# A change to a kernel

A Trainium2 kernel in raw Bass. Each change is traced through the code before it is run; then its result is given, and at the end why.

## The inputs

From the reference program:

~~~python
D_MODEL = 1024
BATCH = 1
SEQ = 256
DEPTH = 2
GRID_W = 64
CTX_LEN = 256
N_MIXERS = 2
N_GLA_LAYERS = (DEPTH + 1) // 2
N_MLA_LAYERS = DEPTH // 2
EPS = 1e-6
GLA_HEADS = 4
GLA_DK = D_MODEL // 2 // GLA_HEADS
GLA_DV = D_MODEL // GLA_HEADS
GLA_GATE_RANK = 16
GLA_GATE_NORMALIZER = 16.0
GLA_CHUNK = 64
GLA_IN = 2 * GLA_HEADS * GLA_DK + 2 * GLA_HEADS * GLA_DV
MLA_HEADS = 8
MLA_NOPE = 128
MLA_ROPE = 64
MLA_QK = MLA_NOPE + MLA_ROPE
MLA_V = 128
MLA_Q_RANK = 384
MLA_KV_RANK = 256
MLA_DOWN = MLA_Q_RANK + MLA_KV_RANK + MLA_ROPE
ROPE_THETA = 10000.0
ROPE_FREQS = MLA_ROPE // 4
Q_BLOCK = 128
D_FF = 2816
CONV_W = 3
DEPTH_2 = 1
HEAD_DIM = 64
ATTN_HEADS = 8
ATTN_W = ATTN_HEADS * HEAD_DIM
CONV_W_2 = 256
MEM_HEADS = 4
MEM_W = MEM_HEADS * HEAD_DIM
MIX_W = ATTN_W + CONV_W_2 + MEM_W
N_MEM = 256
DILATED_PATTERNS = ((128, 1), (512, 4), (2048, 16))
ROPE_THETA_2 = 500000.0
ROT_DIM = HEAD_DIM // 4
CONV_K = 31
FFN_CONV_K = 3
NORM_EPS = 1e-6
NEG_INF = -1e30
def setup_inputs(seed=0):
    out = dict(first_inputs(seed))
    for name, value in second_inputs(seed + 1).items():
        if name != "x":
            out[name + "_2"] = value
    return out
def setup_inputs(seed=0):
    import zlib
    import numpy as np
    out = dict(_drawn_inputs(seed))
    spreads = {}
    factors = {'gla_gate_b': 5.015,
     'gla_out_norm': 5.1,
     'mla_q_lora_norm': 8.0,
     'mla_kv_lora_norm': 8.0,
     'mla_q_norm': 8.0,
     'mla_k_norm': 8.0,
     'ffn_conv_b': 6.059,
     'mix_norm_g_2': 7.408,
     'mem_norm_g_2': 8.0,
     'q_norm_g_2': 8.0,
     'k_norm_g_2': 8.0,
     'mq_norm_g_2': 8.0,
     'mk_norm_g_2': 8.0,
     'conv_dw_b_2': 4.762,
     'conv_ln_g_2': 7.767,
     'conv_ln_b_2': 8.0,
     'ffn_norm_g_2': 3.95,
     'ffn_dw_b_2': 4.129}
    for name, (base, spread) in spreads.items():
        noise = np.random.default_rng([zlib.crc32(name.encode()), seed]).standard_normal(out[name].shape)
        drawn = base * np.exp(spread * noise) if base else spread * noise
        out[name] = __import__('jax').numpy.asarray(drawn.astype(out[name].dtype))
    for name, factor in factors.items():
        out[name] = (out[name] * factor).astype(out[name].dtype)
    return out
~~~

## The kernel

This version passes the check below. Parts that the changes do not touch are left out, as marked.

~~~python
from contextlib import ExitStack
import numpy as np
import concourse.bass as bass
from concourse import mybir
F32 = mybir.dt.float32
F32R = mybir.dt.float32r
I32 = mybir.dt.int32
U32 = mybir.dt.uint32
ACT = mybir.ActivationFunctionType
ALU = mybir.AluOpType
AX_X = mybir.AxisListType.X
P = 128
D = 1024
KD = D // P
T = 256
TT = 2 * T
EPS = 1e-6
RING = 4
FF_T = 2816 // P
CH = 64
NCH = TT // CH
GH, MH, AH, MEMH = 4, 8, 8, 4
# ... lines 23 to 32 left out
START = {}
# ... lines 34 to 42 left out
PARAMS = [("c", 16), ("b_ada0", 96), ("b_ada1", 96), ("g_mix0", 16), ("g_mix1", 16), ("g_ffn0", 16), ("g_ffn1", 16),
          ("gate_b", 8), ("g_out", 2), ("g_ql", 3), ("g_kvl", 2), ("g_qn", 1), ("g_qr", 1), ("g_kn", 1), ("g_kr", 1)]
PARAMS += [(f"cw{f}_{t}", 44) for f in range(3) for t in range(3)] + [(f"cb{f}", 44) for f in range(3)]
PARAMS += [("g_smix", 8), ("g_mem", 8), ("g_sq", 1), ("g_sk", 1), ("g_smq", 1), ("g_smk", 1),
# ... lines 47 to 52 stand in the diff
    PCOL[_name] = NPARAM
    NPARAM += _count
CONSTS = [("ident", 128), ("ones", 128), ("blk64", 128), ("sel", 2), ("invf", 1), ("eps", 1)]
CCOL = {}
NCONST = 0
for _name, _count in CONSTS:
    CCOL[_name] = NCONST
    NCONST += _count
def build(nc, wstream, params, consts, x_in, ctx_in, mem_in, pos_in, w2_in, gla_c, mla_c, sec_c, out):
    with ExitStack() as ctx:
# ... lines 63 to 72 stand in the diff
        names += " t_tab t_sin s_ev s_vc s_glu s_qsq s_qss s_qlog s_qrstd s_qn s_sw s_rot s_mu s_xc s_csq s_cvs s_crstd s_cn s_cs s_ch"
        names += " b_s b_sb b_max b_exp b_pn b_t b_pt b_o b_oh so_x dve_step act_step slot_used hi_ready"
        for name in names.split():
# ... lines 76 to 78 left out
        def sb(stack, name, shape, dt=F32):
            return stack.enter_context(nc.sbuf_tensor(name, shape, dt))
        XT = sb(ctx, "XT", [P, KD, TT])
# ... lines 82 to 84 left out
        whi = sb(ctx, "whi", [P, RING, 1024], F32R)
        wlo = sb(ctx, "wlo", [P, RING, 1024], F32R)
# ... lines 87 to 91 left out
        amod = [sb(ctx, f"amod{L}", [P, 32]) for L in (0, 1)]
        rstd = sb(ctx, "rstd", [P, TT])
        ps = ctx.enter_context(nc.psum_tensor("ps", [P, 8, 512], F32))
        with ExitStack() as part:
            Hf0 = sb(part, "Hf0", [P, KD, TT])
# ... lines 97 to 99 left out
            glac = sb(part, "glac", [P, 2 * P + TT])
# ... lines 101 to 111 left out
        with ExitStack() as part:
# ... lines 113 to 118 left out
            sr = sb(part, "sr", [P, 2, TT])
            yf = sb(part, "yf", [P, 2, TT])
        with ExitStack() as part:
# ... lines 122 to 131 stand in the diff
            cq = sb(part, "cq", [P, 3, T])
            ckv = sb(part, "ckv", [P, 2, TT])
            kpe = sb(part, "kpe", [P, TT])
# ... lines 135 to 140 left out
            mv = sb(part, "mv", [P, 4, D])
# ... lines 142 to 150 left out
        with ExitStack() as part:
            Hf2 = sb(part, "Hf2", [P, KD, T])
# ... lines 153 to 155 left out
            secc = sb(part, "secc", [P, P + 2 * T])
# ... lines 157 to 176 left out
        ones = con[:, CCOL["ones"]:CCOL["ones"] + P]
# ... lines 178 to 187 left out
        def hi_slot(act, n, it=0, turns=0):
            r = RAW_OF[n]
            act.wait_ge(raw_in[r % RING], 16 * (r // RING + 1) + 16 * turns)
            if n >= RING:
                act.wait_ge(S["slot_used"], n - RING + 1 + it)
            nc.scalar.activation(whi[:, n % RING, :], raw[:, n % RING, :], ACT.Copy).then_inc(S["hi_ready"], 1)
# ... lines 194 to 199 left out
        def slot_products(pe, n, it, turns, hi_products, lo_products, signal=None):
            pe.wait_ge(S["hi_ready"], n + 1 + it)
            for source, products in ((whi, hi_products), (wlo, lo_products)):
                if source is wlo:
                    pe.wait_ge(raw_done[n % RING], RAW_OF[n] // RING + 1 + turns)
                for o, c0, width, stationary, other, start, stop in products:
                    w = source[:, n % RING, c0:c0 + width]
                    a, b = (w, other) if stationary else (other, w)
                    mm = nc.tensor.matmul(o, a, b, start=start, stop=stop)
            mm.then_inc(signal or S["slot_used"], 1)
        def tile_products(pe, n, it, o, c0, k0, kn_, xhi, xlo, start, stop):
            his, los = [], []
            for k in range(kn_):
                c = c0 + k * P
                his.append((o, c, P, True, xhi(k0 + k), start and k == 0, False))
                his.append((o, c, P, True, xlo(k0 + k), False, False))
                los.append((o, c, P, True, xhi(k0 + k), False, stop and k == kn_ - 1))
# ... lines 217 to 219 left out
        def column_tile(pe, n, bank, xhi, xlo, ntok, it=0, turns=0):
            his, los = tile_products(pe, n, it, ps[:, bank, 0:ntok], 0, 0, KD, xhi, xlo, True, True)
            slot_products(pe, n, it, turns, his, los)
        def first_tiles(pe, n, banks, xhi, xlo, ntok, norm):
# ... lines 224 to 238 stand in the diff
        counters = {"d": 0, "a": 0}
        def dlink(ins):
            counters["d"] += 1
            ins.then_inc(S["dve_step"], 1)
            nc.vector.wait_ge(S["dve_step"], counters["d"])
        def alink(ins):
            counters["a"] += 1
            ins.then_inc(S["act_step"], 1)
            nc.scalar.wait_ge(S["act_step"], counters["a"])
        def mod_products(pe, n, turns, bank):
            for s in range(MOD_UNIT):
                pe.wait_ge(raw_in[(n + s) % RING], 16 * ((n + s) // RING + 1) + 16 * turns)
                for k in (2 * s, 2 * s + 1):
                    g = k % 4
                    mm = nc.tensor.matmul(ps[32 * g:32 * g + 32, bank, :], cs[:, k, :], raw[:, (n + s) % RING, 512 * (k % 2):512 * (k % 2) + 512],
                                          start=k < 4, stop=k >= 4)
                mm.then_inc(raw_done[(n + s) % RING], 1)
        def mod_row(act, n, turns, u, bank):
# ... lines 257 to 261 left out
        def mod_turn(pe, u, bank):
            pe.wait_ge(S["mod_row"], u + 1)
            for j in range(4):
                mm = nc.tensor.matmul(ps[:, bank, 2 * j:2 * j + 2], modrow[:, j * P:(j + 1) * P],
                                      con[:, CCOL["sel"]:CCOL["sel"] + 2], start=True, stop=True)
            mm.then_inc(S["mod_tr"], 1)
        def mod_bias(dve, u, bank, L, in_layer):
            dve.wait_ge(S["mod_tr"], u + 1)
            if isinstance(in_layer, int):
                dst, bias = ada[L][:, 8 * in_layer:8 * in_layer + 8], pc(f"b_ada{L}", 8 * in_layer, 8)
            else:
                dst, bias = ada[L][:, bass.ds(in_layer * 8, 8)], par[:, bass.ds(in_layer * 8 + PCOL[f"b_ada{L}"], 8)]
            nc.vector.tensor_tensor(dst, ps[:, bank, 0:8], bias, ALU.add).then_inc(S["mod_out"], 1)
        def gain_scale(dve, L, n, units):
            dve.wait_ge(S["mod_out"], units)
            part_ = 1 + 3 * n
            nc.vector.scalar_tensor_tensor(amod[L][:, 16 * n:16 * n + 16], ada[L][:, 16 * part_:16 * part_ + 16], 1.0,
                                           pc(f"g_mix{L}" if n == 0 else f"g_ffn{L}", 0, 16), ALU.add, ALU.mult).then_inc(S[f"amod{L}"], 1)
        def head_pe(pe):
# ... lines 281 to 287 stand in the diff
                if u >= 1:
                    mod_turn(pe, u - 1, 2 + u - 1)
            mod_turn(pe, 3, 5)
        def head_act(act):
# ... lines 292 to 309 stand in the diff
        def log_square(dst, sums, n):
# ... lines 311 to 353 stand in the diff
            def low(k):
# ... lines 355 to 370 stand in the diff
            low(KD - 1)
        def ffn_pe(pe, f, ntok, norm):
            s0, t = START[f"up{f}"], f"f{f}"
            xhi, xlo = H(0, TT) if ntok == TT else H(T, T)
            firsts = 3 if ntok == TT else 2
            def four_tiles(i):
                for j in range(4):
                    pe.wait_ge(S[f"{t}_free"], i * 4 + j + 1)
                    if isinstance(i, int) and j < firsts:
                        if j == firsts - 1:
                            first_tiles(pe, s0, range(firsts), xhi, xlo, ntok, norm)
                    else:
                        column_tile(pe, s0 + j, j, xhi, xlo, ntok, i * 4, i * (2 if f == 0 else 1))
                    if f == 0 and j == (firsts - 1 if isinstance(i, int) else 0):
                        pe.wait_ge(S["mod_row"], i + 13)
                        mod_products(pe, RAW["mod_c0"], i * 2, 4)
                if f == 0:
                    pe.wait_ge(S["mod_out"], i + 13)
# ... lines 389 to 392 left out
            d0 = START[f"dn{f}"]
            with pe.Fori(0, 2) as i:
                for m in range(4):
                    pe.wait_ge(S[f"{t}_dn"], i * 4 + m + 1)
                    if f == 0 and m == 1:
                        pe.wait_ge(S["mod_out"], 24)
                    for part_, (k0, kn_) in enumerate(((0, 8), (8, 8), (16, 6))):
                        pe.wait_ge(S[f"{t}_pair"], 2 + k0 + kn_)
                        his, los = tile_products(pe, 0, 0, ps[:, 4 + m, 0:ntok], 0, k0, kn_,
                                                 lambda k: hidhi[:, k, 0:ntok], lambda k: hidlo[:, k, 0:ntok],
                                                 part_ == 0, part_ == 2)
                        slot_products(pe, d0 + 3 * m + part_, i * 12, i * 3, his, los)
# ... lines 405 to 412 stand in the diff
                    for ab in range(2):
                        j = 2 * pair + ab
                        act.wait_ge(S["slot_used"], i * 4 + s0 + j + 1)
                        nc.scalar.activation(u[:, j, 0:ntok], ps[:, j, 0:ntok], ACT.Identity,
                                             scale=pdyn(f"cw{f}_1", i * 4 + j), bias=pdyn(f"cb{f}", i * 4 + j)).then_inc(S[f"{t}_u"], 1)
                        if f == 0 and j == 0:
# ... lines 419 to 430 stand in the diff
        def ffn_dve(dve, f, ntok, gate):
            t = f"f{f}"
            def seg(ap, a, b):
                return ap[:, 0:ntok].rearrange("p (s t) -> p s t", t=T)[:, :, a:b]
            with dve.Fori(0, FF_T // 2) as i:
                for pair in range(2):
                    for j in (2 * pair, 2 * pair + 1):
                        dve.wait_ge(S[f"{t}_u"], i * 4 + j + 1)
                        acc, tile = u[:, j, :], ps[:, j, :]
                        nc.vector.scalar_tensor_tensor(seg(acc, 1, T), seg(tile, 0, T - 1), pdyn(f"cw{f}_0", i * 4 + j), seg(acc, 1, T),
                                                       ALU.mult, ALU.add).then_inc(S[f"{t}_c1"], 1)
                        dve.wait_ge(S[f"{t}_c1"], i * 4 + j + 1)
                        nc.vector.scalar_tensor_tensor(seg(acc, 0, T - 1), seg(tile, 1, T), pdyn(f"cw{f}_2", i * 4 + j), seg(acc, 0, T - 1),
                                                       ALU.mult, ALU.add).then_inc(S[f"{t}_free"], 1)
# ... lines 445 to 455 stand in the diff
            if f == 0:
                gain_scale(dve, 1, 0, 24)
# ... lines 458 to 472 stand in the diff
                y = ps[:, bank, (h * T if ntok == TT else 0):(h * T if ntok == TT else 0) + T]
                if gate is None:
                    ins = nc.vector.tensor_tensor(x, y, x, ALU.add)
                else:
                    L, part_ = gate
                    ins = nc.vector.scalar_tensor_tensor(x, y, ada[L][:, bass.ds(m * 2 + 16 * part_ + h, 1)], x, ALU.mult, ALU.add)
            ins.then_inc(signal, 1)
        def out_pe(pe, stage, xhi, xlo, ntok, signal, split_ready):
            s0 = START[stage]
            for s, v in split_ready:
                pe.wait_ge(s, v)
            with pe.Fori(0, 2) as i:
# ... lines 485 to 505 stand in the diff
            return ps[:, 2 * (ch % 2) + ch // 4, 256 * (ch // 2 % 2):256 * (ch // 2 % 2) + 256]
        def gla_pe(pe):
            xhi, xlo = H(0, TT)
            n = START["gate"]
            pe.wait_ge(S["mod_out"], 4)
            first_tiles(pe, n, (n % 4, (n + 1) % 4), xhi, xlo, TT, "mix0")
            for m in range(8):
# ... lines 513 to 515 left out
                if m >= 1:
                    column_tile(pe, n, n % 4, xhi, xlo, TT)
                h, d = divmod(m, 2)
                if m == 0:
                    pe.wait_ge(S["w2in"], 16)
# ... lines 521 to 528 left out
            for c in range(2):
                banks = [4, 5, 6, 7] if c == 0 else [0, 1, 2, 3]
# ... lines 531 to 604 left out
        def gla_act(act):
# ... lines 606 to 643 left out
            for c in range(2 * GH):
# ... lines 645 to 648 left out
                if c % 2:
                    act.wait_ge(S["g_o"], c + 1)
                    h = c // 2
                    for vt in range(2):
                        ins = nc.scalar.activation(of[:, 2 * h + vt, :], ps[:, OBANK[vt], :], ACT.Copy)
                    ins.then_inc(S["g_of"], 1)
            mod_row(act, RAW["mod_b"] + MOD_UNIT * 8, 0, 12, 5)
            for h in range(GH):
# ... lines 657 to 659 left out
                for vt in range(2):
                    nc.scalar.activation(osq[:, vt, :], of[:, 2 * h + vt, :], ACT.Square).then_inc(S["g_osq"], 1)
            act.wait_ge(S["g_oss"], GH)
            alink(log_square(orstd[:, :, :], ps[:, 0:GH, :], 256))
            inverse_root(orstd[:, :, :]).then_inc(S["g_orstd"], 1)
            for m in range(8):
                n = START["gr"] + m
                act.wait_ge(S["slot_used"], n + 1)
                if m >= 2:
# ... lines 669 to 675 stand in the diff
                least = (qdec, kint)[c % 4 // 2]
                nc.vector.tensor_scalar(least[:, c % 2, :], ps[:, 4 + c % 4, :], pc("gate_b", c), 0.0, ALU.add, ALU.min).then_inc(S["g_zd"], 1)
                if c % 4 == 3:
                    dve.wait_ge(S["g_zd"], c + 1)
                    dve.wait_ge(S["g_l"], c // 4 + 1)
                    for j, least in enumerate((qdec, kint)):
                        G = Hf0[:, c - 3 + 2 * j:c - 1 + 2 * j, :]
                        nc.vector.tensor_tensor(G, least[:, :, :], G, ALU.subtract).then_inc(S["g_G"], 1)
                    dve.wait_ge(S["g_G"], c // 2 + 1)
            for c in range(2):
                for tt in range(4):
                    if tt == 0:
                        dve.wait_ge(S["slot_used"], START["gv"] + 4 * c + 4)
                    nc.vector.tensor_copy(gv[:, tt, c * 512:(c + 1) * 512], ps[:, (4 if c == 0 else 0) + tt, :]).then_inc(S["gvc"], 1)
            dlink(nc.vector.memset(am[:, :, :], 0.0))
            dve.wait_ge(S["glac"], 16)
# ... lines 692 to 757 left out
        MLA_NORM = [(0, 3, 7, 384, T), (3, 2, 6, 256, TT), (5, 1, 5, 64, TT)]
        UP = [(START["uq"] + j, None) for j in range(6)] + [(START[w] + j, half) for w in ("uk", "uv") for j in range(2) for half in range(2)]
# ... lines 760 to 877 left out
        def mla_act(act):
# ... lines 879 to 929 left out
            def exps(h):
                for qt in range(2):
# ... lines 932 to 934 left out
                    nc.scalar.activation(Pm[:, h % 2, qt, :], ps[:, 2 * (h % 2) + qt, :], ACT.Exp, bias=amx[:, h % 2, qt:qt + 1],
# ... lines 936 to 938 left out
            for h in range(MH):
# ... lines 940 to 943 left out
                for qt in range(2):
                    act.wait_ge(S["a_t"], 2 * h + qt + 1)
                    if h >= 1:
# ... lines 947 to 953 stand in the diff
                dve.wait_ge(S["m_cstd"], g + 1)
                nc.vector.reciprocal(mrst[:, g, 0:ntok], mrst[:, g, 0:ntok]).then_inc(S["m_crv"], 1)
                dve.wait_ge(S["m_crv"], g + 1)
                for m in range(m0, m0 + cnt):
                    name, j, _n = MLA_SRC[m]
                    gain = {"ckv": pc("g_kvl", j), "kpe": pc("g_kr"), "cq": pc("g_ql", j)}[name]
                    nc.vector.scalar_tensor_tensor(mla_dst(m), mla_dst(m), gain, mrst[:, g, 0:ntok], ALU.mult, ALU.mult).then_inc(S["m_cn"], 1)
                    dve.wait_ge(S["m_cn"], m + 1)
                    if name == "kpe":
                        continue
                    hi, lo = (ckvhi, ckvlo) if name == "ckv" else (cqhi, cqlo)
                    dlink(nc.vector.tensor_copy(hi[:, j, :], mla_dst(m)))
                    nc.vector.tensor_tensor(lo[:, j, :], mla_dst(m), hi[:, j, :].bitcast(F32), ALU.subtract).then_inc(S["m_clo"], 1)
            def query_norm(j):
                x = mq[:, 2 * j:2 * j + 2, :]
                nc.vector.scalar_tensor_tensor(x, x, gsc[:, 0:1] if j < 4 else gsc[:, 1:2], mrq[:, j, :].rearrange("p (a t) -> p a t", t=T),
                                               ALU.mult, ALU.mult).then_inc(S["m_qn"], 1)
# ... lines 971 to 1026 left out
        def sec_pe(pe):
            xhi, xlo = H(T, T)
            pair = lambda t, p: t[:, 2 * p:2 * p + 2, :].rearrange("p a t -> p (a t)")
# ... lines 1030 to 1044 left out
            for a in range(2, 12):
                tile(a, xhi, xlo)
                if a == 5:
                    for k in range(KD):
                        pe.wait_ge(S["n_msq"], k + 1)
                        mm = nc.tensor.matmul(ps[:, 7, 0:T], ones, Hf2[:, k, :], start=k == 0, stop=k == KD - 1)
# ... lines 1051 to 1067 left out
            for p in range(4):
                pe.wait_ge(S["s_qn"], p + 1)
                pe.wait_ge(S["s_ev"], 9 + p)
                nc.tensor.matmul(ps[:, p, :], secc[:, 0:P], pair(sq_, p), start=True, stop=True).then_inc(S["s_sw"], 1)
# ... lines 1072 to 1078 stand in the diff
            mhi, mlo = (lambda k: memhi[:, k, :]), (lambda k: memlo[:, k, :])
            tile(14, mhi, mlo)
            sums(4)
            tile(15, mhi, mlo)
            pe.wait_ge(S["s_csq"], 2)
            for j in range(2):
                mm = nc.tensor.matmul(ps[:, 7, T:TT], ones, csq[:, j, :], start=j == 0, stop=j == 1)
            mm.then_inc(S["s_cvs"], 1)
# ... lines 1087 to 1102 left out
            def scores(a):
# ... lines 1104 to 1109 left out
                for qt in range(2):
                    mm = nc.tensor.matmul(ps[:, a % 2, qt * T:(qt + 1) * T], sq_[r, tq, qt * P:(qt + 1) * P], sq_[r, tk, :], start=True, stop=True)
                mm.then_inc(S["b_s"], 1)
            def outputs(a):
# ... lines 1114 to 1120 left out
                for kt in range(2):
                    v = svt[:, kt, a * 64:(a + 1) * 64] if a < AH else svm[:, kt, (a - AH) * 64:(a - AH + 1) * 64]
                    mm = nc.tensor.matmul(ps[r0:r0 + 64, 4 + j % 2, 0:T], v, PTb[:, a % 2, kt, :], start=kt == 0, stop=kt == 1)
# ... lines 1124 to 1126 left out
            for a in range(NB):
# ... lines 1128 to 1132 left out
                for qt in range(2):
                    for kt in range(2):
                        c = (2 * qt + kt) * P
                        mm = nc.tensor.transpose(ps[:, 2 + a % 2, c:c + P], Pb[:, a % 2, qt, kt * P:(kt + 1) * P], ident)
# ... lines 1137 to 1141 left out
        def sec_act(act):
            def evac(a):
# ... lines 1144 to 1146 left out
                src = ps[:, a % 4, 0:T]
# ... lines 1148 to 1152 left out
                if a >= 4 and a % 2 == 1:
                    p = (a - 4) // 2
                    act.wait_ge(S["s_ev"], a + 1)
                    nc.scalar.activation(sqs[:, 2 * p:2 * p + 2, :], sq_[:, 2 * p:2 * p + 2, :], ACT.Square).then_inc(S["s_qsq"], 1)
                hi_slot(act, n + RING)
            def head_log(p):
                act.wait_ge(S["s_qss"], p + 1)
                log_square(sqs[:, 2 * p:2 * p + 2, :], ps[:, 6, :].rearrange("p (a t) -> p a t", t=T), 64).then_inc(S["s_qlog"], 1)
            def head_rstd(p, n):
                act.wait_ge(S["s_qlog"], p + n)
                inverse_root(sqs[:, 2 * p:2 * (p + n), :]).then_inc(S["s_qrstd"], 1)
# ... lines 1164 to 1167 left out
            act.wait_ge(S["memin"], 16)
            for k in range(KD):
                nc.scalar.activation(Hf2[:, k, :], memx[:, k, :], ACT.Square).then_inc(S["n_msq"], 1)
# ... lines 1171 to 1177 stand in the diff
                hi_slot(act, START["sv"] + j + RING)
                if j == 0:
                    head_log(3)
# ... lines 1181 to 1184 left out
            for j in range(2):
                nc.scalar.activation(csq[:, j, :], cacc[:, j, :], ACT.Square).then_inc(S["s_csq"], 1)
# ... lines 1187 to 1193 left out
            inverse_root(crst[:, 0, :]).then_inc(S["s_crstd"], 1)
            hi_slot(act, START["mv"] + 1 + RING)
            def exps(a):
                for qt in range(2):
# ... lines 1198 to 1200 left out
                    src = Sb[:, a % 2, qt, :] if a < AH else ps[:, a % 2, qt * T:(qt + 1) * T]
# ... lines 1202 to 1204 left out
            for a in range(NB):
                if a + 1 < NB:
                    exps(a + 1)
                else:
                    act.wait_ge(S["s_cn"], 2)
                    for j in range(2):
                        nc.scalar.activation(csq[:, j, :], cacc[:, j, :], ACT.Silu, scale=pc("ln_g", j), bias=pc("ln_b", j)).then_inc(S["s_cs"], 1)
                act.wait_ge(S["b_t"], a + 1)
                if a >= 2:
# ... lines 1214 to 1220 stand in the diff
            dlink(nc.vector.tensor_copy(t3, posi[:, :]))
            dlink(nc.vector.tensor_scalar(ang, t3, con[:, CCOL["invf"]:CCOL["invf"] + 1], None, ALU.mult))
            dlink(nc.vector.tensor_scalar(turns, ang, float(1 / (2 * np.pi)), 12582912.0, ALU.mult, ALU.add))
            dlink(nc.vector.tensor_scalar(turns, turns, -12582912.0, None, ALU.add))
# ... lines 1225 to 1228 left out
            for cc in (c1, c2, c3):
                dlink(nc.vector.scalar_tensor_tensor(ang, turns, -cc, ang, ALU.mult, ALU.add))
# ... lines 1231 to 1233 left out
            nc.vector.tensor_scalar(tab[:, 0, :], t3, -1.0, float(np.pi / 2), ALU.mult, ALU.add).then_inc(S["t_tab"], 1)
# ... lines 1235 to 1239 left out
            def conv(tap0, tap1):
                for tap in range(tap0, tap1):
                    for j in range(2):
                        if tap == 0:
                            ins = nc.vector.tensor_scalar(cacc[:, j, :], cpad[:, j, 0:T], pc("dw", j), pc("dwb", j), ALU.mult, ALU.add)
                        else:
                            dve.wait_ge(S["s_glu"], 2 * (tap - 1) + j + 1)
                            ins = nc.vector.scalar_tensor_tensor(cacc[:, j, :], cpad[:, j, tap:tap + T], pc("dw", 2 * tap + j), cacc[:, j, :],
                                                                 ALU.mult, ALU.add)
                        ins.then_inc(S["s_glu"], 1)
            def head_norm(p):
# ... lines 1251 to 1253 left out
                nc.vector.scalar_tensor_tensor(x, x, g, r, ALU.mult, ALU.mult).then_inc(S["s_qn"], 1)
            def rotate(p):
# ... lines 1256 to 1258 left out
                x, tmp = sq_[:, 2 * p:2 * p + 2, :], sqs[:, 2 * p:2 * p + 2, :]
                dlink(nc.vector.tensor_tensor(tmp, ps[:, p, :].rearrange("p (a t) -> p a t", t=T), tab[:, 1:2, :].to_broadcast([P, 2, T]), ALU.mult))
                dlink(nc.vector.tensor_tensor(x, x, tab[:, 0:1, :].to_broadcast([P, 2, T]), ALU.mult))
# ... lines 1262 to 1269 stand in the diff
                dve.wait_ge(S["n_xn"], KD * N + k + 1)
                nc.vector.tensor_copy(memhi[:, k, :], Hf2[:, k, :]).then_inc(S["n_hi"], 1)
                dve.wait_ge(S["n_hi"], KD * N + k + 1)
                nc.vector.tensor_tensor(memlo[:, k, :], Hf2[:, k, :], memhi[:, k, :].bitcast(F32), ALU.subtract).then_inc(S["n_lo"], 1)
# ... lines 1274 to 1279 left out
            dve.wait_ge(S["slot_used"], START["sv"] + 4)
# ... lines 1281 to 1284 left out
            for j in range(2):
                nc.vector.scalar_tensor_tensor(cacc[:, j, :], ps[:, 7, 0:T], -1.0 / 256, cacc[:, j, :], ALU.mult, ALU.add).then_inc(S["s_xc"], 1)
# ... lines 1287 to 1293 left out
            def maxes(a):
                dve.wait_ge(S["b_s"], a + 1)
                src = ps[:, a % 2, :].rearrange("p (q k) -> p q k", q=2)
                if a < AH:
# ... lines 1298 to 1301 left out
                    src = Sb[:, a % 2, :, :]
# ... lines 1303 to 1312 left out
            for a in range(NB):
# ... lines 1314 to 1318 left out
                nc.vector.tensor_tensor(x, x, brec[:, a % 2, :].rearrange("p (q o) -> p q o", o=1).to_broadcast([P, 2, T]), ALU.mult).then_inc(S["b_pn"], 1)
# ... lines 1320 to 1325 left out
            out_dve(dve, "so", T, None, S["so_x"])
        def ada_col(L, part_):
            return lambda k, h: ada[L][:, 16 * part_ + 2 * k + h:16 * part_ + 2 * k + h + 1]
        def norms(t):
            full = lambda k: XT[:, k, :]
            half = lambda k: XT[:, k, T:TT]
            dsts = {TT: (lambda k: Hhi[:, k, :], lambda k: Hlo[:, k, :]), T: (lambda k: Hhi[:, k, T:TT], lambda k: Hlo[:, k, T:TT])}
            am_ = lambda L, n: (lambda k, h: amod[L][:, 16 * n + 2 * k + h:16 * n + 2 * k + h + 1])
            am1 = lambda L, n: (lambda k, h: amod[L][:, 16 * n + 2 * k + 1:16 * n + 2 * k + 2])
# ... lines 1335 to 1346 stand in the diff
        END_SLOT, END_SPLIT = NSLOTS, NSPLIT
        def tensor_program(pe):
            for st in PROGRAM:
                if st == "head":
                    head_pe(pe)
                elif st == "gla":
                    gla_pe(pe)
                elif st == "mla":
                    mla_pe(pe)
                elif st == "sec":
                    sec_pe(pe)
                elif st in ("f0", "f1", "f2"):
# ... lines 1359 to 1365 stand in the diff
                    head_act(act)
                elif st == "gla":
                    gla_act(act)
                elif st == "mla":
                    mla_act(act)
                elif st == "sec":
                    sec_act(act)
                elif st in ("f0", "f1", "f2"):
                    ffn_act(act, int(st[-1]), TT if st == "f0" else T)
                else:
                    if st == "mix1":
                        act.wait_ge(S["f0_dn"], 12)
                        act.dma_start(mlac[:, :], mla_c).then_inc(S["mlac"], 16)
                    if st == "smix":
                        act.wait_ge(S["f1_dn"], 12)
                        for dst, src, name in ((memx[:, :, :], mem_in, "memin"), (posi[:, :], pos_in, "posin"), (secc[:, :], sec_c, "secc")):
                            act.dma_start(dst, src).then_inc(S[name], 16)
# ... lines 1383 to 1447 left out
            nc.vector.tensor_copy(cs[:, :, 0:2], amod[0][:, 0:16].rearrange("p (k v) -> p k v", v=2)).then_inc(S["cpad0"], 1)
# ... lines 1449 to 1482 left out
    half = FF_T * P
    mod_units(v["w_ada"][0], 0, 4)
    w1 = v["gla_gate_w1"][0]
    gate = np.zeros((D, P), w1.dtype)
# ... lines 1487 to 1538 left out
    for n, src in (("q", "mla_q_norm"), ("k", "mla_k_norm")):
        p[f"g_{n}n"], p[f"g_{n}r"] = v[src][0][:P, None], both(v[src][0][P:])
    half = FF_T * P
# ... lines 1542 to 1549 left out
    for n, src in (("g_smix", "mix_norm_g_2"), ("g_mem", "mem_norm_g_2"), ("dwb", "conv_dw_b_2"), ("ln_g", "conv_ln_g_2"),
                   ("ln_b", "conv_ln_b_2"), ("g_sffn", "ffn_norm_g_2")):
        p[n] = _columns(v[src][0])
    for n, src in (("g_sq", "q_norm_g_2"), ("g_sk", "k_norm_g_2"), ("g_smq", "mq_norm_g_2"), ("g_smk", "mk_norm_g_2")):
# ... lines 1554 to 1585 left out
    bias = np.where(m > 0, np.log(np.maximum(m, 1)), -1e30).reshape(2, P, T).transpose(1, 0, 2).reshape(P, 2 * T)
# ... lines 1587 to 1608 left out
~~~

## The check

Each version is built for the chip and then run in the instruction-level simulator with its race detector on. The run must end, and the outputs must be finite and agree with the reference within bounds. A version can fail by a data race, a semaphore race, a deadlock, NaN or inf, wrong values, a read of memory that it has not written, or a refusal by the build. The simulator fills memory that was never written with NaN and refuses most reads of bytes that still belong to an earlier tile. The race detector takes semaphore waits and drains, with what follows from them, as order. Queue order serves between TensorE's matmuls and transposes, except in the row-tile case below; on another engine it does not order a compute instruction's write after an earlier compute instruction's read, whatever the distance. It also counts as data races, when nothing orders them, two engines on one PSUM bank and 32-partition quadrant, reads included; two matmuls from different row tiles of one tiling mode into one bank and quadrant; and two Pool instructions in which different Q7 cores both read or both write the same 16 partitions, the cores being counted from each operand's start partition. A wait on an engine's compute instruction covers its earlier compute instructions. Most reads of SBUF or PSUM bytes last written under another tensor's name are refused, padding included.

## Change 1, to the kernel above

~~~diff
--- before.py
+++ after.py
@@ -47,6 +47,10 @@
            ("dw", 62), ("dwb", 2), ("ln_g", 2), ("ln_b", 2), ("g_sffn", 8)]
 SUMMED = ["mix0", "ffn0", "mix1", "ffn1", "smix", "sffn"]
 NORMS = ["mix0", "ffn0", "mix1", "ffn1", "smix", "smem", "sffn"]
+NBANKS = {"mix0": ((6, 7), 7, (4, 5, 6)), "mix1": ((0, 1), 3, (4, 5, 6)), "smix": ((0, 1), 3, (4, 5, 6)),
+          "ffn0": ((4, 5), 6, (7, 4, 5)), "ffn1": ((4, 5), 6, (7, 4, 5)), "sffn": ((4, 5), 6, (7, 4, 5))}
+HID_BANK = 6
+LN_EXP = "natural_log_exp_and_others"
 PCOL = {}
 NPARAM = 0
 for _name, _count in PARAMS:
@@ -63,10 +67,10 @@
         def sem(name):
             return ctx.enter_context(nc.semaphore(name))
         S = {}
-        names = "xin ctxin parin constin w2in glac mlac secc memin posin outd csil cpad0 amod0 amod1 warm  mod_row mod_tr mod_out"
-        names += " n_sq n_msq n_ss n_std n_rv n_xn n_hi n_lo"
+        names = "xin ctxin parin constin w2in glac mlac secc memin posin outd csil cpad0 amod0 amod1  mod_row mod_tr mod_out"
+        names += " n_sq n_tot n_msq n_ss n_rv n_xn n_hi n_lo"
         for t in ("f0", "f1", "f2"):
-            names += f" {t}_u {t}_c1 {t}_free {t}_s {t}_hf {t}_pair {t}_dn"
+            names += f" {t}_u {t}_c1 {t}_free {t}_s {t}_hf {t}_hi {t}_pair {t}_dn"
         names += " z1 gqk gvc g_z g_abs g_l g_zd g_G g_b g_e g_q g_kt g_kst g_sc g_am g_U g_S g_o g_of g_osq g_oss g_orstd g_on g_sr g_y go_x"
         names += " m_dn m_csq m_css m_cstd m_crv m_cn m_clo m_half m_ev m_qsq m_qss m_qlog m_qrstd m_qn m_ksq m_kss m_klog m_krstd m_kn m_sw m_rot"
         names += " a_s a_max a_exp a_pn a_t a_pt a_o a_oh mo_x"
@@ -122,10 +126,6 @@
             hidhi = sb(part, "hidhi", [P, FF_T, TT], F32R)
             hidlo = sb(part, "hidlo", [P, FF_T, TT], F32R)
             u = sb(part, "u", [P, 4, TT])
-            sg = sb(part, "sg", [P, TT])
-            hf = rstd
-        with ExitStack() as part:
-            Hff = sb(part, "Hff", [P, KD, TT])
         with ExitStack() as part:
             Hf1 = sb(part, "Hf1", [P, KD, TT])
             mlac = sb(part, "mlac", [P, P + 2 * T])
@@ -224,15 +224,23 @@
             for s in range(len(banks)):
                 pe.wait_ge(S["hi_ready"], n + s + 1)
                 pe.wait_ge(raw_done[(n + s) % RING], RAW_OF[n + s] // RING + 1)
+            base = KD * NORMS.index(norm)
+            def low_part(k):
+                pe.wait_ge(S["n_lo"], base + k + 1)
+                for s, bank in enumerate(banks):
+                    o, r, c = ps[:, bank, 0:ntok], (n + s) % RING, slice(k * P, (k + 1) * P)
+                    mm = nc.tensor.matmul(o, whi[:, r, c], xlo(k), start=False, stop=k == KD - 1)
+                    if k == KD - 1:
+                        mm.then_inc(S["slot_used"], 1)
             for k in range(KD):
-                pe.wait_ge(S["n_lo"], KD * NORMS.index(norm) + k + 1)
+                pe.wait_ge(S["n_hi"], base + k + 1)
                 for s, bank in enumerate(banks):
                     o, r, c = ps[:, bank, 0:ntok], (n + s) % RING, slice(k * P, (k + 1) * P)
                     nc.tensor.matmul(o, whi[:, r, c], xhi(k), start=k == 0, stop=False)
-                    nc.tensor.matmul(o, whi[:, r, c], xlo(k), start=False, stop=False)
-                    mm = nc.tensor.matmul(o, wlo[:, r, c], xhi(k), start=False, stop=k == KD - 1)
-                    if k == KD - 1:
-                        mm.then_inc(S["slot_used"], 1)
+                    nc.tensor.matmul(o, wlo[:, r, c], xhi(k), start=False, stop=False)
+                if k >= 1:
+                    low_part(k - 1)
+            low_part(KD - 1)
         def normed(t):
             return S["n_lo"], KD * (NORMS.index(t) + 1)
         block = ctx.enter_context(nc.Block())
@@ -281,7 +289,7 @@
             pe.wait_ge(S["cpad0"], 2)
             for u in range(4):
                 if u == 3:
-                    norm_pe(pe, "mix0", TT, Hf0)
+                    norm_pe(pe, "mix0", TT)
                 if u >= 2:
                     pe.wait_ge(S["mod_row"], u - 1)
                 mod_products(pe, RAW["mod_a"] + MOD_UNIT * u, 0, u % 2)
@@ -292,18 +300,22 @@
             for u in range(4):
                 mod_row(act, RAW["mod_a"] + MOD_UNIT * u, 0, u, u % 2)
                 if u == 2:
-                    norm_std(act, "mix0", TT)
+                    norm_root(act, "mix0", TT)
             for n in range(RING):
                 hi_slot(act, n)
         def head_dve(dve):
             dve.wait_ge(S["xin"], 16)
             dve.wait_ge(S["ctxin"], 16)
-            for m in range(-1, KD):
-                square_sum(dve, "mix0", m, TT, Hf0)
+            for m in range(KD):
+                x, square = XT[:, m, :], Hf0[:, m % 2, :]
+                if m == 0:
+                    nc.vector.tensor_tensor(rstd[:, :], x, x, ALU.mult).then_inc(S["n_tot"], 1)
+                    continue
+                dlink(nc.vector.tensor_tensor(square, x, x, ALU.mult))
+                dve.wait_ge(S["n_tot"], m)
+                nc.vector.tensor_tensor(rstd[:, :], rstd[:, :], square, ALU.add).then_inc(S["n_tot"], 1)
             for u in range(4):
                 mod_bias(dve, u, 2 + u, 0, u)
-                if u == 2:
-                    norm_reciprocal(dve, "mix0", TT)
             gain_scale(dve, 0, 0, 4)
         def std(dst, sums, n):
             return nc.scalar.activation(dst, sums, ACT.Sqrt, scale=1.0 / n, bias=eps)
@@ -311,43 +323,45 @@
             return nc.scalar.activation(dst, sums, ACT.Ln, scale=1.0 / n, bias=eps)
         def inverse_root(x):
             return nc.scalar.activation(x, x, ACT.Exp, scale=-0.5)
-        def norm_std(act, t, ntok):
+        def norm_root(act, t, ntok):
+            bank = NBANKS[t][1]
             act.wait_ge(S["n_ss"], NORMS.index(t) + 1)
-            std(rstd[:, 0:ntok], ps[:, 7, 0:ntok], D).then_inc(S["n_std"], 1)
-        def square_sum(dve, t, m, ntok, work):
-            base = (1 + 2 * KD) * SUMMED.index(t)
-            half, total = work[:, 0, 0:ntok], work[:, 1, 0:ntok]
-            if isinstance(m, int) and m < 0:
-                nc.vector.memset(total, 0.0).then_inc(S["n_sq"], 1)
-                return
-            dve.wait_ge(S["n_sq"], m * 2 + base + 1)
-            x = XT[:, m, TT - ntok:TT]
-            nc.vector.tensor_tensor(half, x, x, ALU.mult).then_inc(S["n_sq"], 1)
-            dve.wait_ge(S["n_sq"], m * 2 + base + 2)
-            nc.vector.tensor_tensor(total, total, half, ALU.add).then_inc(S["n_sq"], 1)
-        def norm_pe(pe, t, ntok, work):
-            pe.wait_ge(S["n_sq"], (1 + 2 * KD) * (SUMMED.index(t) + 1))
-            nc.tensor.matmul(ps[:, 7, 0:ntok], ones, work[:, 1, 0:ntok], start=True, stop=True).then_inc(S["n_ss"], 1)
-        def norm_act(act, t, src, ready, ntok, scale, shift, Hf, hi, lo):
+            alink(log_square(ps[:, bank, 0:ntok], ps[:, bank, 0:ntok], D))
+            inverse_root(ps[:, bank, 0:ntok]).then_inc(S["n_rv"], 1)
+        def square(act, t, m, ntok, signal):
+            act.wait_ge(signal, m + 5)
+            if m >= 2:
+                act.wait_ge(S["n_tot"], KD * SUMMED.index(t) + m - 1)
+            nc.scalar.activation(ps[:, NBANKS[t][0][m % 2], 0:ntok], XT[:, m, TT - ntok:TT], ACT.Square).then_inc(S["n_sq"], 1)
+        def square_total(dve, t, m, ntok):
+            N = SUMMED.index(t)
+            part_, total = ps[:, NBANKS[t][0][m % 2], 0:ntok], rstd[:, 0:ntok]
+            dve.wait_ge(S["n_sq"], KD * (N - 1) + m + 1)
+            if m == 0:
+                ins = nc.vector.tensor_copy(total, part_)
+            else:
+                dve.wait_ge(S["n_tot"], KD * N + m)
+                ins = nc.vector.tensor_tensor(total, part_, total, ALU.add)
+            ins.then_inc(S["n_tot"], 1)
+        def norm_pe(pe, t, ntok):
+            pe.wait_ge(S["n_tot"], KD * (SUMMED.index(t) + 1))
+            nc.tensor.matmul(ps[:, NBANKS[t][1], 0:ntok], ones, rstd[:, 0:ntok], start=True, stop=True).then_inc(S["n_ss"], 1)
+        def norm_act(act, t, src, ready, ntok, scale, shift, hi, lo):
             N = NORMS.index(t)
             if t != "mix0":
-                norm_std(act, t, ntok)
+                norm_root(act, t, ntok)
             for k in range(KD):
                 act.wait_ge(S["n_xn"], KD * N + k + 1)
                 for h in range(ntok // T):
                     seg = slice(h * T, (h + 1) * T)
+                    x = ps[:, NBANKS[t][2][k % 3], seg]
                     if shift is None:
-                        ins = nc.scalar.activation(hi(k)[:, seg], Hf[:, k, seg], ACT.Copy)
+                        ins = nc.scalar.activation(hi(k)[:, seg], x, ACT.Copy)
                     else:
-                        ins = nc.scalar.activation(hi(k)[:, seg], Hf[:, k, seg], ACT.Identity, bias=shift(k, h))
+                        ins = nc.scalar.activation(hi(k)[:, seg], x, ACT.Identity, bias=shift(k, h))
                 ins.then_inc(S["n_hi"], 1)
-        def norm_reciprocal(dve, t, ntok):
-            dve.wait_ge(S["n_std"], NORMS.index(t) + 1)
-            nc.vector.reciprocal(rstd[:, 0:ntok], rstd[:, 0:ntok]).then_inc(S["n_rv"], 1)
-        def norm_dve(dve, t, src, ready, ntok, scale, shift, Hf, hi, lo):
+        def norm_dve(dve, t, src, ready, ntok, scale, shift, hi, lo):
             N = NORMS.index(t)
-            if t != "mix0":
-                norm_reciprocal(dve, t, ntok)
             dve.wait_ge(S["n_rv"], N + 1)
             for s, v in ready:
                 dve.wait_ge(s, v)
@@ -355,16 +369,20 @@
                 dve.wait_ge(S["n_hi"], KD * N + k + 1)
                 for h in range(ntok // T):
                     seg = slice(h * T, (h + 1) * T)
+                    x = ps[:, NBANKS[t][2][k % 3], seg]
                     if shift is None:
-                        ins = nc.vector.tensor_tensor(lo(k)[:, seg], Hf[:, k, seg], hi(k)[:, seg].bitcast(F32), ALU.subtract)
+                        ins = nc.vector.tensor_tensor(lo(k)[:, seg], x, hi(k)[:, seg].bitcast(F32), ALU.subtract)
                     else:
-                        ins = nc.vector.scalar_tensor_tensor(lo(k)[:, seg], Hf[:, k, seg], shift(k, h), hi(k)[:, seg].bitcast(F32),
+                        ins = nc.vector.scalar_tensor_tensor(lo(k)[:, seg], x, shift(k, h), hi(k)[:, seg].bitcast(F32),
                                                              ALU.add, ALU.subtract)
                 ins.then_inc(S["n_lo"], 1)
             for k in range(KD):
+                if k >= 3:
+                    dve.wait_ge(S["n_lo"], KD * N + k - 2)
                 for h in range(ntok // T):
                     seg = slice(h * T, (h + 1) * T)
-                    ins = nc.vector.scalar_tensor_tensor(Hf[:, k, seg], src(k)[:, seg], scale(k, h), rstd[:, seg], ALU.mult, ALU.mult)
+                    ins = nc.vector.scalar_tensor_tensor(ps[:, NBANKS[t][2][k % 3], seg], src(k)[:, seg], scale(k, h),
+                                                         ps[:, NBANKS[t][1], seg], ALU.mult, ALU.mult)
                 ins.then_inc(S["n_xn"], 1)
                 if k >= 1:
                     low(k - 1)
@@ -405,8 +423,7 @@
         def ffn_act(act, f, ntok):
             s0, t = START[f"up{f}"], f"f{f}"
             raw_turns = 2 if f == 0 else 1
-            nc.scalar.activation(sg[:, 0:1], amod[0][:, 0:1], ACT.Silu).then_inc(S["warm"], 1)
-            act.wait_ge(S["warm"], f + 1)
+            nc.scalar.preload_act_table(ACT.Silu)
             with act.Fori(0, FF_T // 2) as i:
                 for pair in range(2):
                     act.wait_ge(S[f"{t}_pair"], i * 2 + pair + 1)
@@ -419,12 +436,21 @@
                             mod_row(act, RAW["mod_c0"], i * 2, i + 13, 4)
                         hi_slot(act, s0 + RING + j, i * 4, i * raw_turns)
                     act.wait_ge(S[f"{t}_free"], i * 4 + 4 + 2 * pair + 2)
-                    nc.scalar.activation(sg[:, 0:ntok], u[:, 2 * pair + 1, 0:ntok], ACT.Silu).then_inc(S[f"{t}_s"], 1)
+                    act.wait_ge(S[f"{t}_pair"], i * 2 + pair + 2)
+                    nc.scalar.activation(ps[:, HID_BANK, 0:ntok], u[:, 2 * pair + 1, 0:ntok], ACT.Silu).then_inc(S[f"{t}_s"], 1)
+                    act.wait_ge(S[f"{t}_hf"], i * 2 + pair + 1)
+                    k = i * 2 + pair
+                    nc.scalar.activation(hidhi[:, k, 0:ntok], ps[:, HID_BANK, 0:ntok], ACT.Copy).then_inc(S[f"{t}_hi"], 1)
             d0 = START[f"dn{f}"]
-            if f < 2:
-                with act.Fori(0, 2) as i:
-                    for j in range(12):
-                        hi_slot(act, d0 + RING + j, i * 12, i * 3)
+            following = ("mix1", "smix", None)[f]
+            if following:
+                nc.scalar.preload_act_table_set(LN_EXP)
+                for j in range(24):
+                    if j % 3 == 0 and j >= 3:
+                        square(act, following, j // 3 - 1, ntok, S[f"{t}_dn"])
+                    if j == 23:
+                        square(act, following, KD - 1, ntok, S[f"{t}_dn"])
+                    hi_slot(act, d0 + RING + j)
             else:
                 for j in range(24 - RING):
                     hi_slot(act, d0 + RING + j)
@@ -445,11 +471,10 @@
                     dve.wait_ge(S[f"{t}_free"], i * 4 + 4 + 2 * pair + 2)
                     dve.wait_ge(S[f"{t}_s"], i * 2 + pair + 1)
                     k = i * 2 + pair
-                    nc.vector.tensor_tensor(hf[:, 0:ntok], sg[:, 0:ntok], u[:, 2 * pair, 0:ntok], ALU.mult).then_inc(S[f"{t}_hf"], 1)
-                    dve.wait_ge(S[f"{t}_hf"], i * 4 + 2 * pair + 1)
-                    nc.vector.tensor_copy(hidhi[:, k, 0:ntok], hf[:, 0:ntok]).then_inc(S[f"{t}_hf"], 1)
-                    dve.wait_ge(S[f"{t}_hf"], i * 4 + 2 * pair + 2)
-                    nc.vector.tensor_tensor(hidlo[:, k, 0:ntok], hf[:, 0:ntok], hidhi[:, k, 0:ntok].bitcast(F32),
+                    hf = ps[:, HID_BANK, 0:ntok]
+                    nc.vector.tensor_tensor(hf, hf, u[:, 2 * pair, 0:ntok], ALU.mult).then_inc(S[f"{t}_hf"], 1)
+                    dve.wait_ge(S[f"{t}_hi"], k + 1)
+                    nc.vector.tensor_tensor(hidlo[:, k, 0:ntok], hf, hidhi[:, k, 0:ntok].bitcast(F32),
                                             ALU.subtract).then_inc(S[f"{t}_pair"], 1)
                 if f == 0:
                     mod_bias(dve, i + 13, 5, 1, i + 1)
@@ -458,15 +483,13 @@
                 gain_scale(dve, 1, 1, 24)
             d0 = START[f"dn{f}"]
             following = ("mix1", "smix", None)[f]
+            for m in range(KD):
+                dve.wait_ge(S["slot_used"], d0 + 3 * m + 3)
+                add_residual(m, 4 + m % 4, ntok, gate, S[f"{t}_dn"])
+                if following and m >= 1:
+                    square_total(dve, following, m - 1, ntok)
             if following:
-                square_sum(dve, following, -1, ntok, u)
-            with dve.Fori(0, 2) as i:
-                for m in range(4):
-                    dve.wait_ge(S["slot_used"], i * 12 + d0 + 3 * m + 3)
-                    add_residual(i * 4 + m, 4 + m, ntok, gate, S[f"{t}_dn"])
-                    if following:
-                        dve.wait_ge(S[f"{t}_dn"], i * 4 + m + 5)
-                        square_sum(dve, following, i * 4 + m, ntok, u)
+                square_total(dve, following, KD - 1, ntok)
         def add_residual(m, bank, ntok, gate, signal):
             for h in range(2 - ntok // T, 2):
                 x = XT[:, m, h * T:(h + 1) * T]
@@ -485,21 +508,25 @@
                 for j in range(4):
                     pe.wait_ge(signal, i * 4 + j + 1)
                     column_tile(pe, s0 + j, j, xhi, xlo, ntok, i * 4, i)
-        def out_act(act, stage):
+        FOLLOWING = {"go": "ffn0", "mo": "ffn1", "so": "sffn"}
+        def out_act(act, stage, ntok, signal):
             s0 = START[stage]
-            with act.Fori(0, 2) as i:
-                for j in range(4):
-                    hi_slot(act, s0 + RING + j, i * 4, i)
+            nc.scalar.preload_act_table_set(LN_EXP)
+            for m in range(KD):
+                if m >= 1:
+                    square(act, FOLLOWING[stage], m - 1, ntok, signal)
+                if m < KD - 1:
+                    hi_slot(act, s0 + RING + m)
+            square(act, FOLLOWING[stage], KD - 1, ntok, signal)
+            hi_slot(act, s0 + RING + KD - 1)
         def out_dve(dve, stage, ntok, gate, signal):
             s0 = START[stage]
-            following = {"go": "ffn0", "mo": "ffn1", "so": "sffn"}[stage]
-            square_sum(dve, following, -1, ntok, Hff)
-            with dve.Fori(0, 2) as i:
-                for j in range(4):
-                    dve.wait_ge(S["slot_used"], i * 4 + s0 + j + 1)
-                    add_residual(i * 4 + j, j, ntok, gate, signal)
-                    dve.wait_ge(signal, i * 4 + j + 5)
-                    square_sum(dve, following, i * 4 + j, ntok, Hff)
+            for m in range(KD):
+                dve.wait_ge(S["slot_used"], s0 + m + 1)
+                add_residual(m, m % 4, ntok, gate, signal)
+                if m >= 1:
+                    square_total(dve, FOLLOWING[stage], m - 1, ntok)
+            square_total(dve, FOLLOWING[stage], KD - 1, ntok)
         ORDER = [[0, 1, 2, 3, 4, 5, 6, 7], [3, 2, 1, 0, 7, 6, 5, 4]]
         OBANK = (4, 6)
         def update(ch):
@@ -669,7 +696,7 @@
                     act.wait_ge(S["g_y"], 2 * (m - 1))
                 nc.scalar.activation(sr[:, m % 2, :], ps[:, 4 + m % 4, :], ACT.Silu).then_inc(S["g_sr"], 1)
                 hi_slot(act, n + RING)
-            out_act(act, "go")
+            out_act(act, "go", TT, S["go_x"])
         def gla_dve(dve):
             for c in range(2 * GH):
                 dve.wait_ge(S["g_abs"], c + 1)
@@ -947,7 +974,7 @@
                         act.wait_ge(S["a_o"], h)
                     nc.scalar.activation(PTm[:, :, qt * P:(qt + 1) * P], ps[:, 4 + qt, :].rearrange("p (k q) -> p k q", q=P),
                                          ACT.Copy).then_inc(S["a_pt"], 1)
-            out_act(act, "mo")
+            out_act(act, "mo", T, S["mo_x"])
         def mla_dve(dve):
             dlink(nc.vector.tensor_scalar(gsc[:, :], par[:, PCOL["g_qn"]:PCOL["g_qn"] + 2], 192.0 ** -0.5, None, ALU.mult))
             for g, (m0, cnt, bank, n, ntok) in enumerate(MLA_NORM):
@@ -1072,7 +1099,7 @@
             tile(12, xhi, xlo)
             tile(13, xhi, xlo)
             pe.wait_ge(S["s_glu"], 62)
-            pe.wait_ge(S["n_std"], NORMS.index("smem") + 1)
+            pe.wait_ge(S["n_rv"], NORMS.index("smem") + 1)
             for j in range(2):
                 mm = nc.tensor.matmul(ps[:, 7, 0:T], ones, cacc[:, j, :], start=j == 0, stop=j == 1)
             mm.then_inc(S["s_mu"], 1)
@@ -1171,7 +1198,9 @@
             for a in range(4, 12):
                 evac(a)
                 if a == 6:
-                    norm_std(act, "smem", T)
+                    act.wait_ge(S["n_ss"], NORMS.index("smem") + 1)
+                    alink(log_square(rstd[:, 0:T], ps[:, 7, 0:T], D))
+                    inverse_root(rstd[:, 0:T]).then_inc(S["n_rv"], 1)
                 if a >= 6 and a % 2 == 0:
                     head_log((a - 6) // 2)
             for j in range(4):
@@ -1214,7 +1243,7 @@
                     act.wait_ge(S["b_o"], a - 1)
                 nc.scalar.activation(PTb[:, a % 2, :, :].rearrange("p k (q t) -> p q k t", t=P),
                                      ps[:, 2 + a % 2, :].rearrange("p (q k t) -> p q k t", q=2, k=2), ACT.Copy).then_inc(S["b_pt"], 1)
-            out_act(act, "so")
+            out_act(act, "so", T, S["so_x"])
         def sec_dve(dve):
             dve.wait_ge(S["posin"], 16)
             ang, turns, t3 = tab[:, 1, :], tab[:, 2, :], tab[:, 3, :]
@@ -1262,8 +1291,6 @@
                 nc.vector.tensor_tensor(x, x, tmp, ALU.add).then_inc(S["s_rot"], 1)
             conv(0, 16)
             N = NORMS.index("smem")
-            dve.wait_ge(S["n_std"], N + 1)
-            nc.vector.reciprocal(rstd[:, 0:T], rstd[:, 0:T]).then_inc(S["n_rv"], 1)
             dve.wait_ge(S["n_rv"], N + 1)
             for k in range(KD):
                 nc.vector.scalar_tensor_tensor(Hf2[:, k, :], memx[:, k, :], pc("g_mem", k), rstd[:, 0:T], ALU.mult, ALU.mult).then_inc(S["n_xn"], 1)
@@ -1335,12 +1362,12 @@
             ad1 = lambda L, n: (lambda k, h: ada[L][:, 16 * n + 2 * k + 1:16 * n + 2 * k + 2])
             g = lambda name: (lambda k, h: pc(name, k))
             return {
-                "mix0": (full, [(S["amod0"], 1)], TT, am_(0, 0), ada_col(0, 0), Hf0, *dsts[TT]),
-                "ffn0": (full, [(S["amod0"], 2)], TT, am_(0, 1), ada_col(0, 3), Hff, *dsts[TT]),
-                "mix1": (full, [(S["amod1"], 1)], TT, am_(1, 0), ada_col(1, 0), Hf1, *dsts[TT]),
-                "ffn1": (half, [(S["amod1"], 2)], T, am1(1, 1), ad1(1, 3), Hff, *dsts[T]),
-                "smix": (half, [], T, g("g_smix"), None, Hf2, *dsts[T]),
-                "sffn": (half, [], T, g("g_sffn"), None, Hff, *dsts[T]),
+                "mix0": (full, [(S["amod0"], 1)], TT, am_(0, 0), ada_col(0, 0), *dsts[TT]),
+                "ffn0": (full, [(S["amod0"], 2)], TT, am_(0, 1), ada_col(0, 3), *dsts[TT]),
+                "mix1": (full, [(S["amod1"], 1)], TT, am_(1, 0), ada_col(1, 0), *dsts[TT]),
+                "ffn1": (half, [(S["amod1"], 2)], T, am1(1, 1), ad1(1, 3), *dsts[T]),
+                "smix": (half, [], T, g("g_smix"), None, *dsts[T]),
+                "sffn": (half, [], T, g("g_sffn"), None, *dsts[T]),
             }
         PROGRAM = ["head", "mix0", "gla", "ffn0", "f0", "mix1", "mla", "ffn1", "f1", "smix", "sec", "sffn", "f2"]
         LAST = S["f2_dn"]
@@ -1359,7 +1386,7 @@
                     ffn_pe(pe, int(st[-1]), TT if st == "f0" else T, {"f0": "ffn0", "f1": "ffn1", "f2": "sffn"}[st])
                 else:
                     if st != "mix0":
-                        norm_pe(pe, st, norms(st)[st][2], u if st in ("mix1", "smix") else Hff)
+                        norm_pe(pe, st, norms(st)[st][2])
         def scalar_program(act):
             for st in PROGRAM:
                 if st == "head":
~~~

### Trace

1. Hunks in order.
- `NBANKS` gives each norm but `smem` two square banks, a sum bank and three work banks; `HID_BANK = 6`.
- Semaphores: `warm` and `n_std` go; `n_tot` and three `{t}_hi` come.
- SBUF: `sg`, `Hff` and the alias `hf = rstd` go.
- `first_tiles`: the high products wait on `n_hi`, the low ones on `n_lo`.
- Head: squares are summed into `rstd` through `Hf0[:, m % 2]`.
- Norm helpers: Ln and Exp in place in PSUM; ScalarE squares; normed rows in three rotating banks.
- `ffn_act`, `ffn_dve`: the hidden product moves to bank 6; the down loops are unrolled with squares.
- `out_act`, `out_dve` and their calls: unrolled, with squares.
- `smem`: ScalarE writes `rstd` and increments `n_rv`.
- `norms` and `norm_pe` lose the `Hf` argument.

2. Head sum. Trip m=1 writes `Hf0[:,1]` and its add raises `n_tot` to 2. Does m=3 overwrite that half too early? Trip m=2 holds `dve.wait_ge(S["n_tot"], m)` with value 2, which orders it. The count ends at 8, and `norm_pe` waits `KD * (0 + 1)` = 8.

3. Counts. `mix0` never increments `n_sq`. For `ffn0` (N=1), `KD * (N - 1) + m + 1` runs 1..8, matching the first eight squares; for `sffn` (N=5) it runs 33..40. `square` at m=2 of `ffn0` waits `n_tot` 8+2−1 = 9, the total of m=0, the last reader of bank 4. At m=7 it waits 14, the total of m=5 in bank 5. These agree.

4. Rotating banks. For `mix0`, k=0,1,2 write banks 4,5,6 and k=3 returns to bank 4. It waits `n_lo` ≥ `KD * N + k - 2` = 1, which is `low(0)`, issued at k=1. `low(0)` waited `n_hi` 1, so ScalarE's read is finished too. At k=7 (bank 5) the wait is 5, which is `low(4)`, also bank 5. ScalarE reads a bank only between `n_xn` and `n_hi`, while VectorE works on the other two and the sum bank. `n_rv` orders ScalarE's in-place Exp before VectorE's reads of the sum bank.

5. Earlier users of the `mix0` banks. `mod_turn` writes banks 4 and 5 and `mod_bias` reads them. `norm_dve` waits `amod0` 1, raised by `gain_scale` after `mod_out` 4, so those reads are complete.

6. TensorE beside a running norm. The Trainium skill, "PSUM — Partial Sum Buffer", states that two engines on one bank and quadrant collide, reads included. `first_tiles` uses two of banks 0..3 in `gla` against 4..7, and `range(firsts)` = 0..2 or 0..1 in the FFNs against 4..7. For `smix` the loop starts at a=2 with bank `a % 4`, which leaves banks 0 and 1 against 3..6. The call for `mix1` is left out. `low_part(7)` waits `n_lo` base+8, which covers every VectorE access and, through `n_hi`, ScalarE's. Later matmuls into bank 3, bank 4 (`mod_products`) or 4..7 follow it in TensorE order.

7. Accumulation. Each bank gets `start=k == 0` on its first matmul and `stop` on its last low product, with three products per k as before. `slot_used` still rises once per bank in slot order. `n_hi` has a second source in `sec_dve`, but those increments follow `low(7)` of `smix`, which waited for all of ScalarE's.

8. Bank 6 in the FFN. The passing `ffn_pe` waits `pair` 2+16+6 = 24 for 22 increments, so the start value is 2 and `hidlo(k)` leaves k+3. The new wait `i * 2 + pair + 2` is k+2: at k=0 it is met by the start value, at k=11 it is 13 (`hidlo(10)`), at k=21 it is 23 (`hidlo(20)`). The chain is Silu, `_s`, multiply, `_hf` k+1, Copy, `_hi` k+1, subtract, `_pair`. `_hf` now rises once per k, and both new waits fit. At k=0 bank 6 was the sum bank; ScalarE has waited `slot_used` s0+1, raised after `n_lo` base+8. The down tile m=2 writes bank 6 after m=0 has waited `pair` 24.

9. Can ScalarE's wait on `_hf` close a cycle? The multiply needs `_u`, `_free` and `_s`, all from work already issued. In f0, `mod_bias` at the end of trip i needs `mod_row` of the same trip, issued at j=0, and tiles whose `hi_slot` came earlier. Nothing waits backwards.

10. Unrolled down stage. At j=3, `square(0)` waits `dn` 5, which needs slot d0+2; `hi_slot` has reached d0+6. At j=12, `square(3)` needs d0+11 with d0+15 done. At j=23, `square(7)` waits 12 and needs d0+23 with d0+26 done. VectorE runs residual m, then total m−1, whose square needs only residual m−1 and total m−3. `out_act` is alike: `square(7)` needs slot s0+7, prepared at m=3. The table `RAW_OF` is left out.

11. First squares into old banks. For `mix1` and `smix`, banks 0 and 1 were last read by the `u` activation and the taps; the wait on `dn` covers earlier VectorE work, which had waited `_u`. For `ffn0`, banks 4 and 5 were read by the `sr` Silu; that order passes through `split_ready`, whose values are left out. The out tiles use banks 0..3 and the down tiles 4..7, each disjoint from its square banks.

12. `rstd`. Its first write is m=0 of the head. Each later `tensor_copy(total, part_)` follows the previous `norm_pe` read through `n_ss`, `n_rv` and the stage between. For `smem`, ScalarE writes it after `n_ss` 6, which covers the `smix` matmul. `sec_dve` waits `n_rv` 6, and TensorE's rewrite of bank 7 waits the same value, which follows the Ln read.

13. Lost writers. `Hf2` is written by the Square of `memx` before its matmul reads it, after `memin`, issued behind `f1_dn` 12. The writers of `G` in `Hf0` and the uses of `Hf1` are left out. The removed `warm` wait is replaced in effect by the `slot_used` wait before each `u` write.

14. Legality. The same skill page allows VectorE one PSUM tensor input and 4-byte PSUM writes. The norm multiply reads `XT` and the sum bank; `low` reads a bank and `hi`; the total reads a bank and `rstd`; `tensor_tensor(hf, hf, u...)` reads bank 6 and `u`. All PSUM outputs are F32. ScalarE already writes F32R into `whi`. The Trainium skill, "ScalarE: Activation LUTs", names `natural_log_exp_and_others` as holding both functions; of the two preload calls the Trainium skill does not say. SBUF shrinks, and semaphores grow by two.

15. Weighing. No printed line gives a fault on any schedule. What stays open lies in omitted lines or the builder: the banks of the `mix1` first tiles, reads of `Hf1`, and the preload calls. The riskiest new access is the Silu write into bank 6 after VectorE's last read, closed by `act.wait_ge(S[f"{t}_pair"], i * 2 + pair + 2)`. The version is expected to pass.

Verdict before the run: it passes the check (chance of passing: 66 in 100).

### Result

The version passed the check. It also gave the right result on a Trainium2 chip.

## Why change 1 passed

A near version failed with a data race:

~~~text
RaceCondition: Single-core race (core 0)
WRITE(ps) without proper synchronization with prior op READ(ps) which is DVE instruction #27, but this WRITE is only synchronized with DVE instructions through #26.
Prior Instruction I-7136 : DVE TensorScalarPtr wait:S[n_hi]>=1 out=[dt.float32r@Hlo_set:[[4096, 128], [1, 256]]] in=[dt.float32@ps_set+2048:[[4096, 128], [1, 256]], dt.float32@ada0_set:[[96, 128], [1, 1]], dt.float32@Hhi_set:[[4096, 128], [1, 256]]] op0=AluOpType.add reverse0=False op1=AluOpType.subtract reverse1=False apply_transpose=False is_tensor_scalar_addr=False is_scalar_tensor_tensor=True is_tensor_tensor_scan=False negate_second_output=False 
[cut]
~~~

From that version to this one:

~~~diff
--- before.py
+++ after.py
@@ -378,4 +378,6 @@
                 ins.then_inc(S["n_lo"], 1)
             for k in range(KD):
+                if k >= 3:
+                    dve.wait_ge(S["n_lo"], KD * N + k - 2)
                 for h in range(ntok // T):
                     seg = slice(h * T, (h + 1) * T)
~~~

The change moves the normed rows from a buffer with one row per k (`Hf[:, k, seg]`) into three PSUM banks used in turn, `NBANKS[t][2][k % 3]`, so trip k overwrites what `low(k - 3)` read. Both instructions run on VectorE, and the check states that queue order there does not order a write after an earlier read. That rule comes from the check and the message. `dve.wait_ge(S["n_lo"], KD * N + k - 2)` supplies the order: for `mix0`, k=3 returns to bank 4 and waits for 1, the increment of `low(0)`; k=7 waits for 5, from `low(4)`, both in bank 5. `low` itself waits on `n_hi`, so ScalarE's read is covered too.

The near version lacks these two lines. Its message names a read by I-7136, waiting `n_hi>=1`, from `ps_set+2048`, which is bank 4 at 512 elements a bank, with operands `ada0` and `Hhi` and output `Hlo`: the first half of `low(0)` in `mix0`. The write is cut from the message; in the printed code the next write into bank 4 after that read is the k=3 multiply. It was ordered only through DVE #26: before it VectorE had waited `n_hi` 2, which rests on `n_xn` 2, raised by the k=1 multiply just ahead of `low(0)`, which is #27. The near version on a chip: not run.

The trace in hindsight. Step 4 decided it: it ran k=3 and k=7 through the rotating banks and closed the reuse with the `n_lo` wait, the line the near version lacks. Step 15 named the bank 6 Silu as riskiest instead. Steps 6, 8, 10, 11 and 13 rested on left-out lines: the tile calls for `mix1` and `smix`, the start value 2 of `pair` (inferred from the wait for 24), the start values of `dn` and the out signals, `split_ready`, and the uses of `Hf1`. The pass settles these and the two preload calls: the build took them, no race was reported, and the chip result was right.

To carry over. When a change replaces a buffer with one row per trip by a few PSUM banks used in turn, find the last reader of each bank and check that the next write is ordered after it, by a wait on that reader's semaphore, a drain or what follows from them, also when both run on VectorE. Count the wait value at the first trip that wraps and at the last.
